# A change to a kernel

A Trainium2 kernel in raw Bass. Each change is traced through the code before it is run; then its result is given, and at the end why.

## The inputs

From the reference program:

~~~python
D_MODEL = 1024
BATCH = 1
SEQ = 256
DEPTH = 2
EPS = 1e-6
D_FF = -(-8 * D_MODEL // (3 * 256)) * 256
POOL_WINDOWS = (2, 4, 8, 16)
POOL_WIDTH = D_MODEL // 2
POOL_GROUP = POOL_WIDTH // len(POOL_WINDOWS)
HGRN_HEADS = 4
HGRN_DK = 128
HGRN_DV = (D_MODEL // 2) // HGRN_HEADS
HGRN_CHUNK = 64
HGRN_KW = HGRN_HEADS * HGRN_DK
HGRN_VW = HGRN_HEADS * HGRN_DV
HYB_IN = POOL_WIDTH + 2 * HGRN_KW + 2 * HGRN_VW
HYB_OUT = POOL_WIDTH + HGRN_VW
DIL_GROUPS = ((128, 1), (512, 4), (2048, 16))
ATT_HEADS_PER_GROUP = 8
ATT_HEAD_DIM = 64
ATT_GROUP_WIDTH = ATT_HEADS_PER_GROUP * ATT_HEAD_DIM
N_ATT_HEADS = len(DIL_GROUPS) * ATT_HEADS_PER_GROUP
ATT_QKV = 3 * len(DIL_GROUPS) * ATT_GROUP_WIDTH
ATT_OUT = ATT_GROUP_WIDTH
REL_BUCKETS = 32
REL_MAX_DIST = 2048
N_HYB = (DEPTH + 1) // 2
N_ATT = DEPTH // 2
D_MIX = D_MODEL
FOX_HEADS = 8
FOX_HEAD_DIM = 64
FOX_WIDTH = FOX_HEADS * FOX_HEAD_DIM
Q_BLOCK = 128
S5_WIDTH = D_MIX - FOX_WIDTH
S5_GROUP = 16
S5_STATE = 64
def setup_inputs(seed=0):
    out = dict(first_inputs(seed))
    for name, value in second_inputs(seed + 1).items():
        if name != "x":
            out[name + "_2"] = value
    return out
def setup_inputs(seed=0):
    import zlib
    import numpy as np
    out = dict(_drawn_inputs(seed))
    spreads = {}
    factors = {'s5_a_re_2': 64.0,
     's5_a_im_2': 33.464,
     's5_log_dt_2': 41.136,
     's5_b_re_2': 40.496,
     's5_b_im_2': 38.424,
     's5_c_re_2': 51.176,
     's5_c_im_2': 43.112,
     's5_b_glu_2': 52.529,
     'mlstm_conv_b_2': 27.375,
     'mlstm_i_bias_2': 36.987,
     'moe_b_group_2': 22.079,
     'moe_b_expert_2': 26.955}
    for name, (base, spread) in spreads.items():
        noise = np.random.default_rng([zlib.crc32(name.encode()), seed]).standard_normal(out[name].shape)
        drawn = base * np.exp(spread * noise) if base else spread * noise
        out[name] = jnp.asarray(drawn.astype(out[name].dtype))
    for name, factor in factors.items():
        out[name] = (out[name] * factor).astype(out[name].dtype)
    return out
~~~

## The kernel

This version passes the check below. Parts that the changes do not touch are left out, as marked.

~~~python
import math
from contextlib import ExitStack
import numpy as np
import concourse.bass as bass
from concourse import mybir
ALU = mybir.AluOpType
ACTF = mybir.ActivationFunctionType
F32 = mybir.dt.float32
F32R = mybir.dt.float32r
I32 = mybir.dt.int32
AX = mybir.AxisListType
P = 128
S = 256
D = 1024
# ... lines 15 to 47 left out
def weight_plan():
    out, first = [], {}
# ... lines 50 to 66 left out
    def rows(name, count):
        for i in range(count):
            d(name, (0,), i * P)
    for l in range(2):
        first["hyb" if l == 0 else "att"] = len(out)
        if l == 0:
            cols("hyb_w_in", (0, 10))
            rows("hyb_w_out", 8)
        else:
# ... lines 76 to 88 left out
            rows("att_w_out", 4)
        first["ffn", l] = len(out)
# ... lines 91 to 93 left out
    for l in range(2):
        first["fox" if l == 0 else "mls"] = len(out)
        if l == 0:
            cols("even_w_in_2", (1544, 2), (0, 1), (512, 1), (1024, 1), (256, 1), (768, 1), (1280, 1))
            rows("even_w_out_2", 8)
        else:
            for kind, pair in MLS_ORDER:
                cols("odd_w_in_2", (1024 * "qkvo".index(kind) + pair * 256, 1))
            rows("odd_w_out_2", 8)
        first["moe", l] = len(out)
# ... lines 104 to 110 left out
    return out, first
# ... lines 112 to 139 left out
            at = FIRST["att"] + 2
        pieces = {3: (12, 12, 13, 13, 16, 17, 17, 18), 4: (22, 22, 22, 22, 23, 24, 25, 26)}.get(p, range(at, at + 8))
        for k in range(8):
            if 8 * p + k not in ADA_BEHIND_LEVELS:
                step.setdefault(pieces[k], []).append(8 * p + k)
        last = pieces[7]
        if part == 2 and p != 3:
            last = max(last, FIRST[STAGES[n]] + ROWS_LOADED + 8)
        total[last + 1] = p
        if p != 3:
            end[last + (3 if p < 5 else 4)] = p
        at = last + (4 if p < 5 else 5)
    return step, total, end
# ... lines 153 to 160 stand in the diff
    place, count, before, load = [], [], [], {}
    times, last = {}, {}
    for x in range(96):
        if x < 16:
            i = x
        elif x < 24:
            i = (0, 1, 11, 12, 17, 16, 15, 11)[x - 16]
        elif x < 32:
            i = (0, 1, 16, 15, 18, 19, 20, 21)[x % 8]
        elif x < 40:
            i = (0, 1, 18, 28, 29, 19, 20, 21)[x % 8]
        elif x < 80:
            i = (0, 1, 22, 23, 24, 25, 26, 27)[x % 8]
        else:
            i = x % 2
        times[i] = times.get(i, 0) + 1
        place.append(i)
        count.append(times[i])
        before.append(last.get(i))
        if x >= 20:
            early = piece[x] - (9 if 24 <= x < 28 else 3 if 28 <= x < 32 else 8 if 32 <= x < 40 else 6)
            if 22 <= i < 28:
                early = max(early, FIRST["ffn", 0])
            load.setdefault(max(early, piece.get(before[x], 0)), []).append(x)
        last[i] = x
    return place, count, before, load
ADA_PLACE, ADA_COUNT, ADA_BEFORE, ADA_LOAD = ada_places()
def raw_plan():
    place, count, before = [], [], []
    last, times, near, far = {}, {}, 0, 0
    for n, (_, kind, _, _, _) in enumerate(PLAN):
        if kind in "mn":
            x = far % (NRAW + NFAR)
            far += 1
        else:
            x = near % NRAW
            near, far = near + 1, 0
        place.append(x)
        times[x] = times.get(x, 0) + 1
        count.append(times[x])
        before.append(last.get(x))
        last[x] = n
    return place, count, before
# ... lines 204 to 206 left out
        self.sem, self.n = sem, 0
class Own:
    def __init__(self, e, sig):
        self.e, self.sig, self.last = e, sig, None
    def __call__(self, ins, sig=None):
        sig = sig or self.sig
# ... lines 213 to 216 left out
    def frees(self, ins, u):
        sem, n = u.free
        ins.then_inc(sem, 1)
        self.last = (sem, n)
        return self.last
    def wait(self, at=None):
        sem, n = at or self.last
# ... lines 224 to 226 left out
        self.b, self.fill, self.free, self.before, self.piece = b, fill, free, before, piece
class Ring:
    def __init__(self, base, fill, free):
        self.base, self.fill, self.free = base, fill, free
        size = len(fill)
        self.i, self.filled, self.freed, self.prior, self.uses = 0, [0] * size, [0] * size, [None] * size, {}
# ... lines 233 to 236 left out
        before = []
# ... lines 238 to 251 left out
        self.uses[tag] = u
# ... lines 253 to 257 left out
def rep(ap, n):
    return ap.unsqueeze(1).to_broadcast([ap.shape[0], n, ap.shape[1]])
def wide(ap, n):
    return ap.unsqueeze(2).to_broadcast([ap.shape[0], ap.shape[1], n])
# ... lines 262 to 269 left out
def build(nc, a, out):
    ctx = ExitStack()
    with ctx:
        def sb(name, cols, dt=F32):
            return ctx.enter_context(nc.sbuf_tensor(name, [P, cols], dt))
# ... lines 275 to 280 left out
        def sig(name):
            return Sig(ctx.enter_context(nc.semaphore(name)))
        PSA = ctx.enter_context(nc.psum_tensor("PSA", [P, 2048], F32))
        PSB = ctx.enter_context(nc.psum_tensor("PSB", [P, 2048], F32))
# ... lines 285 to 291 left out
        ACC = sb("ACC", 1024)
        AD = sb("AD", 2048)
# ... lines 294 to 297 left out
        RS = sb("RS", 1024)
        WR = sb("WR", NRAW * 1024)
        WH = sb("WH", NSPLIT * 1024, F32R)
        WL = sb("WL", NSPLIT * 1024, F32R)
        ARR = rounded("ARR", ARENA)
        AR = sb("AR", ARENA)
        MC = sb("MC", 168)
        SM = sb("SM", 800)
        CT = sb("CT", CN)
        PR = sb("PR", PN)
        scratch = nc.dram_tensor("bias_rows", [24, 384], F32, kind="Internal")
        s_in, s_x, s_invc, s_poolw, s_aux = (sig(f"s_{n}_landed") for n in ("in", "x", "invc", "poolw", "aux"))
        s_brow, s_btab, s_foxg, s_mlsg = (sig(f"s_{n}_landed") for n in ("brow", "btab", "foxg", "mlsg"))
        s_glu, s_out, s_gate, s_lnrow = (sig(f"s_{n}_landed") for n in ("glu", "out", "gaterow", "lnrow"))
# ... lines 312 to 318 stand in the diff
        s_gh, s_gl = sig("s_gh_made"), sig("s_gl_made")
        ring = Ring(0, [sig(f"s_bank{i}_filled").sem for i in range(4)], [sig(f"s_bank{i}_free").sem for i in range(4)])
        pring = Ring(6, [sig(f"s_bank{i}_filled").sem for i in (6, 7)], [sig(f"s_bank{i}_free").sem for i in (6, 7)])
        gring = Ring(4, [sig(f"s_bank{i}_filled").sem for i in (4, 5)], [sig(f"s_bank{i}_free").sem for i in (4, 5)])
        def ada_ring(p):
            return pring if p < 2 else gring if p == 3 else ring
        def par(name, a0=0, n=None, p=P):
            at, w = PO[name]
            n = w - a0 if n is None else n
            return PR[0:p, at + a0:at + a0 + n]
        def cst(name, a0=0, n=None, p=P):
            at, w = CO[name]
            n = w - a0 if n is None else n
            return CT[0:p, at + a0:at + a0 + n]
        ident, onesd = cst("ident"), cst("onesd")
        xh, xl = v3(XH[:, :], 8), v3(XL[:, :], 8)
        gh, gl = v3(GH[:, :], 8), v3(GL[:, :], 8)
        t2 = v3(T2[:, :], 8)
# ... lines 337 to 343 stand in the diff
            o = (b % 4) * 512
            return t[p0:p0 + p, o + lo:o + hi]
        def quarter(t, b):
            return t[:, 512 * b:512 * b + 512]
        def score_at(u, qt):
            return u.b * 512 + (0 if qt else 256)
        def row_of(i, k):
            return ident[0:k, i:i + 1].to_broadcast([k, P])
        def raw_slot(n):
            x = RAW_PLACE[n]
            return WR[:, x * 1024:x * 1024 + 1024] if x < NRAW else eraw[x - NRAW]
        def hi_slot(n):
            return WH[:, n % NSPLIT * 1024:n % NSPLIT * 1024 + 1024]
# ... lines 357 to 359 left out
        def used(n):
            stage = sum(1 for x in ends if x <= n)
# ... lines 362 to 369 left out
        STAGE = {n: i for i, n in enumerate(FIRST)}
        SPLIT = {n: i for i, n in enumerate(x for x in FIRST if x[0] != "moe")}
# ... lines 372 to 381 left out
        ada_at = [AD[:, 1024 * i:1024 * i + 1024] for i in range(2)]
        ada_at += [AR[:, x:x + 1024] for x in range(2048, 15360, 1024)] + [T1[:, 0:1024]]
        ada_at += [YH, AR[:, 13824:14848]]
        ada_at += [AR[:, x:x + 1024] for x in range(1024, 5120, 1024)]
        ada_at += [AR[:, x:x + 1024] for x in range(7168, 13312, 1024)]
        ada_at += [AR[:, x:x + 1024] for x in (0, 5376)]
        accs = (ACC[:, :], AR[:, 1024:2048])
# ... lines 389 to 413 left out
        sHr, Nn = v3(RS[:, :], 4), v3(ACC[:, :], 4)
# ... lines 415 to 422 left out
        mnm, mem = SM[:, 500:532], SM[:, 532:564]
        mden, mrd = SM[:, 564:580], SM[:, 580:596]
# ... lines 425 to 438 left out
        def small(n):
            sm_at[0] += n
            return SM[:, sm_at[0] - n:sm_at[0]]
        rl = v3(SM[:, 600:640], 2)
# ... lines 443 to 445 left out
        r_order, r_mg = small(4), small(2)
        r_sel, r_es = v4(small(32), 2, 4), v3(small(8), 2)
        r_e1, r_o2, r_l2 = small(2), v3(small(8), 2), v3(small(8), 2)
        r_e2, r_p2, r_w1, r_w2 = small(2), small(2), small(2), small(2)
        sm_at[0] = 64
        r_c, r_zero, r_end, r_base, r_le = (small(4) for _ in range(5))
        r_qq, r_q, r_a, r_tf = v3(small(8), 2), small(2), small(1), small(NJOB)
        etab = [small(8) for _ in range(2)]
        eshare_at = sm_at[0]
        eshare = v4(small(32), 2, 4)
        ecount = [eshare[:, 0, 0, :]] + [small(4) for _ in range(NJOB - 2)] + [eshare[:, 1, 3, :]]
        r_tile, r_job = small(NJOB).bitcast(I32), small(NJOB).bitcast(I32)
        assert sm_at[0] <= 448, sm_at
# ... lines 459 to 464 stand in the diff
        s_neg, s_exp, s_val, s_td = (sig(f"s_{n}_made") for n in ("neg", "exp", "val", "td"))
        s_s5a, s_s5d, s_s5b, s_s5p = sig("s_s5_act"), sig("s_s5_dve"), sig("s_s5_blk"), sig("s_s5_pool")
        s_trig, s_ang, s_grot, s_ys = (sig(f"s_{n}_made") for n in ("trig", "ang", "grot", "ys"))
        s_rows = sig("s_headrows_made")
        s_lsa, s_lsd, s_cpos = sig("s_logsig_act"), sig("s_logsig_dve"), sig("s_cpos_made")
        s_glua, s_pad, s_conv, s_silu = (sig(f"s_{n}_made") for n in ("glua", "pad", "conv", "silu"))
        s_md, s_msb, s_mg, s_mh = (sig(f"s_{n}_made") for n in ("mdec", "msb", "mg", "mh"))
        s_open = sig("s_gates_open")
        s_rd, s_ra = sig("s_route_dve"), sig("s_route_act")
        s_s5r = sig("s_s5_read")
        s_ot, s_rx, s_glum, s_em = (sig(f"s_{n}_made") for n in ("ot", "route", "glum", "em"))
        s_eol = sig("s_eout_low_made")
        s_ta, s_lg, s_upa = (sig(f"s_{n}_made") for n in ("first_t2", "logits", "first_upd"))
# ... lines 478 to 486 left out
        def _(e):
            taken = [0]
            def mm(o, l, r, start, stop, skip=False):
                return e.matmul(o, l, r, start=start, stop=stop, skip_group_check=skip)
# ... lines 491 to 493 left out
                return e.matmul(o, ll, rh, start=False, stop=stop, skip_group_check=True)
            def use(tag, k=1, of=ring, fill=None, free=None):
                u = of.take(tag, taken[0] - 1, k, fill, free)
                for sem, n in u.before:
                    e.wait_ge(sem, n)
                return u
            def busy(count):
                prior = ring.prior[ring.i]
                if prior:
                    e.wait_ge(*prior)
                for _ in range(count):
                    mm(bank(ring.base + ring.i, 0, 256), ident, cst("hm", 0, 256), True, True)
            def ada_total(p):
# ... lines 507 to 513 stand in the diff
                else:
# ... lines 515 to 522 stand in the diff
                e.wait_ge(s_lo.sem, n + 1)
                return n, hi_slot(n), lo_slot(n)
            def half_of_features(u, half, stage):
                n, h, l = piece()
                h, l = v3(h, 4), v3(l, 4)
                for f in range(2):
                    for k in range(4):
                        kk = 4 * half + k
                        if n - FIRST[stage] < 2 and f == 0:
                            e.wait_ge(s_xl.sem, 8 * SPLIT[stage] + kk + 1)
                        t = mm3(bank(u.b, f * 256, f * 256 + 256), h[:, k, f * P:(f + 1) * P],
                                l[:, k, f * P:(f + 1) * P], xh[:, kk, :], xl[:, kk, :],
                                half == f == k == 0, kk == 7)
                t.then_inc(used(n)[0], 1)
            def features(tag, stage, free=None):
                u = use(tag, fill=used(taken[0] + 1), free=free)
# ... lines 539 to 541 left out
            def column(tag, stage):
                u = use(tag, fill=used(taken[0]))
# ... lines 544 to 561 left out
            def tokens(tag):
                u = use(tag, fill=used(taken[0] + 1))
# ... lines 564 to 566 left out
            def down(i, made, first, last, bank_of=lambda b: 4 + b):
                n, h, l = piece()
                e.wait_ge(s_gl.sem, made)
                for b in range(4):
                    ts, fs = slice(b // 2 * P, b // 2 * P + P), slice(b % 2 * 512, b % 2 * 512 + 512)
                    t = mm3(bank(bank_of(b)), gh[:, i, ts], gl[:, i, ts], h[:, fs], l[:, fs], first, last)
# ... lines 573 to 576 left out
            def down_by_tiles(rows, made, last, bank_of=lambda b: 4 + b):
                ps = []
                for m in range(2):
                    ts = slice(m * P, m * P + P)
                    for x, i in enumerate(rows):
                        end = last and x == len(rows) - 1
# ... lines 583 to 594 left out
            def into_features(stage, src, by, ready, each=1):
                st = STAGE[stage]
                for j in range(8):
                    o = j % each * 256
                    if o == 0:
                        u = use(("tp", st, j), free=(s_t2.sem, 8 * st + j + each))
# ... lines 601 to 614 left out
            def layer_norm(k):
                st = STAGE[STAGES[5 + k]]
                for m in range(2):
                    each = 2 if m else 4
                    for j in range(0, 8, each):
                        u = use(("tp", st, m, j),
# ... lines 621 to 631 left out
            def layer_norm_and_logits(k):
# ... lines 633 to 635 left out
                for m in range(2):
                    each = 4 if k and m == 0 else 2
                    for j in range(0, 8, each):
                        u = use(("tp", st, m, j),
# ... lines 640 to 657 left out
            def turn(i, src, n, made):
                u = use(("pt", i), 1 if n <= 4 else 2, of=pring)
# ... lines 660 to 663 left out
            def turn_out(stage, src, tiles):
                us = [use((stage, "tf", f), free=(s_gl.sem, GLB[stage] + f // 2 + 1)) for f in range(0, 4, 2)]
# ... lines 666 to 676 left out
            shifts = use(("ada", 1), of=pring)
            e.wait_ge(s_csil.sem, 1)
            for x in ADA_BY_PE:
                if x == ADA_BY_PE[2]:
                    pre(0)
                if x == ADA_BY_PE[3]:
                    ada_total(0)
                e.wait_ge(s_ada[ADA_PLACE[x]].sem, 16 * ADA_COUNT[x])
                for f in range(8):
                    mm(bank(shifts.b, f, f + 1), ada_at[ADA_PLACE[x]][:, f * P:(f + 1) * P], csil[:, x - 8:x - 7],
                       x == ADA_BY_PE[0] and f == 0, False, skip=True)
            e.wait_ge(s_adastep.sem, ada_count(15))
            for f in range(8):
                t = mm(bank(shifts.b, f, f + 1), accs[1][:, f * P:(f + 1) * P], onesd[:, 0:1], False, f == 7, skip=True)
# ... lines 691 to 699 left out
            for s in range(2):
                u = use(("pp", s))
# ... lines 702 to 706 left out
            def level(li):
                e.wait_ge(s_lev.sem, li + 1)
                for half in range(2):
                    u = use(("lev", li, half), of=pring if li % 2 else ring)
# ... lines 711 to 715 left out
            for s in range(2):
                u = use(("v", s), fill=used(taken[0] + 1))
# ... lines 718 to 722 left out
            for s in range(2):
                u = use(("g", s), fill=used(taken[0] + 1))
# ... lines 725 to 730 left out
            u = use("cross")
# ... lines 732 to 735 left out
            u = use("o", 2)
# ... lines 737 to 746 left out
            e.wait_ge(*gring.uses["ada", 3].free)
            down(0, 1, True, False)
            u = use("ss")
# ... lines 750 to 755 left out
            u = use("rb", 2, free=(s_yh.sem, 1))
# ... lines 757 to 779 left out
            def bias_rows(at):
                if at == 4:
                    u = use("brow")
# ... lines 783 to 792 left out
            def att_scores(i):
# ... lines 794 to 798 left out
                u = use(("as", i), 2)
                at = score_at(u, qt)
                for g in (0, 2, 1) if qt else (0, 1, 2):
                    tile, o = g * 4 + h // 2, (h + g // 2) % 2 * 64
                    t = mm(PSA[:, at + g * n:at + g * n + n],
                           aqf[o:o + 64, tile, qt * P:qt * P + P], akf[o:o + 64, tile, 0:n], True, True, skip=True)
# ... lines 805 to 840 left out
            def s5_blocks(at):
                for k, (where, src) in enumerate(((15, lambda r, i: blk[:, r * 512 + i * P:r * 512 + i * P + P]),
                                                  (27, lambda r, i: v4(blk, 2, 4)[:, r, i, :]))):
                    if at == where:
                        e.wait_ge(s_s5b.sem, 1 + k)
                        for r in range(2):
                            u = use(("s5t", k, r))
# ... lines 848 to 853 left out
            u = use("fgate")
# ... lines 855 to 859 left out
            def s5_in(i):
                for pair in range(2):
                    us = [use(("s5b", i, 2 * pair + x)) for x in range(2)]
                    for r in range(2):
                        for x, u in enumerate(us):
                            rows = slice(64 * pair + 32 * x, 64 * pair + 32 * x + 32)
                            t = mm(bank(u.b, r * 256, r * 256 + 256), BT[r][rows, i, :], fuf[rows, i, :], True, True)
                            if r:
                                t.then_inc(u.fill[0], 1)
            def s5_out(i):
                u = use(("s5y", i))
                e.wait_ge(s_grot.sem, i + 1)
                for x, (r, src) in enumerate(((0, sHr), (0, Nn), (1, sC[i]), (1, sS[i]))):
                    for jj in range(4):
                        t = mm(bank(u.b, 0, 256, p=32, p0=32 * jj), CTt[r][:, i, 32 * jj:32 * jj + 32], src[:, jj, :],
                               x == 0, x == 3, skip=True)
# ... lines 876 to 896 left out
            def fox_scores(i):
# ... lines 898 to 901 left out
                u = use(("fs", i), free=(s_exp.sem, 16 + i + 1))
                mm(bank(u.b, n - P, n), ident, cst("causal"), True, False, skip=True)
                t = mm(bank(u.b, 0, n), fq_at[h % 2][:, h // 2, qt * P:qt * P + P], fk_at[h % 2][:, h // 2, 0:n],
                       False, True, skip=True)
# ... lines 906 to 929 left out
            def gate_units(us, ks):
                for s, u in enumerate(us):
                    for f in range(2):
                        for k in ks:
                            ff = 2 * s + f
                            t = mm(bank(u.b, f * 256, f * 256 + 256), glu[k // 2][:, k % 2, ff * P:ff * P + P],
                                   YS[:, k, :], k == f == 0, k == 3, skip=True)
# ... lines 937 to 940 left out
            us = [use(("glu", s)) for s in range(2)]
# ... lines 942 to 951 left out
            def ranks(l):
                busy(2)
                u = use((("moe", l), "ranks"))
# ... lines 955 to 961 left out
            def gather(l, tile):
                u = use((("moe", l), "in", tile), 2, free=(s_xlj.sem, 4 * l + 2 * tile + 2))
# ... lines 964 to 970 left out
            def places(l, tile):
                u = use((("moe", l), "places", tile), 2)
# ... lines 973 to 978 left out
            def moe(l):
# ... lines 980 to 997 left out
                def turn_product(i):
                    u = use((stage, "turned", i), free=(s_gl.sem, GLB[stage] + i + 1))
# ... lines 1000 to 1021 left out
                def open_back(b):
                    use((stage, "back", b), fill=(s_y.sem, 4 * STAGE[stage] + b + 1),
                        free=(s_v.sem, 4 * (2 * l + 1) + b + 1))
                def put_back(b, jobs):
                    u = ring.uses[stage, "back", b]
                    for j in jobs:
                        for low, made in enumerate((s_eout, s_eol)):
                            e.wait_ge(made.sem, 2 * NJOB * l + 2 * j + b % 2 + 1)
                            t = mm(bank(u.b), eperm[j][:, b // 2 * P:b // 2 * P + P], quarter(eouts[j][low], b % 2),
                                   j == low == 0, low == 1 and j == NJOB - 1, skip=True)
# ... lines 1032 to 1037 left out
                for i in range(NTURN + 1):
                    j, x = divmod(i, 4)
                    if i < NTURN:
                        u = use((stage, "gu", i), fill=used(taken[0] + 3))
# ... lines 1042 to 1071 left out
            u = use("mgate", free=(s_mg.sem, 2))
# ... lines 1073 to 1077 left out
            def mls_project(kind, p, half):
                if half == 0:
                    free = (s_pad.sem, 4 * p + 2 * "qk".index(kind) + 2) if kind in "qk" else None
                    u = use(("m" + kind, p), fill=used(taken[0] + 1), free=free)
# ... lines 1082 to 1087 left out
            def mls_scores(i):
# ... lines 1089 to 1092 left out
                u = use(("ms", i))
                mm(bank(u.b, 0, n), mqk[0][:, h, qt * P:qt * P + P], mqk[1][:, h, 0:n], True, True)
                mm(bank(u.b, 256 + n - P, 256 + n), ident, cst("causal"), True, False, skip=True)
                t = mm(bank(u.b, 256, 256 + n), row_of(h, 8), mg[:, 0:n], False, True, skip=True)
# ... lines 1097 to 1113 left out
            u = use("mgt")
# ... lines 1115 to 1122 left out
            for i in range(18):
                if i < 16:
                    mls_scores(i)
                if i == 16:
                    for b in range(4):
                        use(("mdown", b), fill=(s_y.sem, 4 * STAGE["mls"] + b + 1), free=(s_v.sem, 8 + b + 1))
# ... lines 1129 to 1143 left out
        def _(e):
# ... lines 1145 to 1150 left out
            def hi_to(n):
                while high[0] <= min(n, KNOWN[known[0]]):
# ... lines 1153 to 1158 left out
                    A(e.copy(hi_slot(m), raw_slot(m)), s_hi)
            def filled(u):
                if u.piece >= 0:
                    hi_to(u.piece + LOOK)
                e.wait_ge(*u.fill)
# ... lines 1164 to 1191 left out
            def layer_norm_by_tiles(k):
                hi_to(ends[4 + k] - 1 + LOOK)
                st = STAGE[STAGES[5 + k]] if k < 3 else None
                def squares(m):
                    e.wait_ge(s_mu.sem, 2 * k + m + 1)
                    square(PSB[:, m * 1024:m * 1024 + 1024], XT[:, m * 1024:m * 1024 + 1024], st_ln[:, 8 + m:9 + m],
# ... lines 1198 to 1208 left out
                if k % 2 == 0:
                    for j in range(k + 2, 8):
                        keep(0, j, k + 2)
                if k == 1:
                    for j in range(8):
                        keep(0, j, 4)
                if k < 3:
                    for j in range(8):
                        keep(1, j)
            def keep_turned(i, n, dst, val):
                u = pring.uses["pt", i]
                filled(u)
                if i % 16 >= 2:
# ... lines 1222 to 1227 stand in the diff
                    filled(u)
                    A(e.copy(gh[:, f:f + 2, :], v3(bank(u.b), 2)), s_gh)
            e.wait_ge(s_in.sem, 32)
            A(act(csil, par("c"), ACTF.Silu), s_csil)
            e.wait_ge(s_e0.sem, 1)
            A(act(h_e0, h_e0, ACTF.Exp), s_ahyb)
            e.wait_ge(s_x.sem, 32)
            pre(0)
            for s in range(2):
# ... lines 1237 to 1242 stand in the diff
                act(Fh[:, s * 512:(s + 1) * 512], bank(u.b), ACTF.Sigmoid)
                A.frees(act(Kh[:, s * 512:(s + 1) * 512], bank(u.b), ACTF.Sigmoid, scale=-1.0), u)
            for s in range(2):
                u = ring.uses["pp", s]
                filled(u)
                act(YP[:, 2 * s, :], bank(u.b, 0, 256), ACTF.Copy, scale=par("pscale", 2 * s, 1))
                A.frees(act(YP[:, 2 * s + 1, :], bank(u.b, 256, 512), ACTF.Copy, scale=par("pscale", 2 * s + 1, 1)), u)
            A.wait()
            A(e.copy(gh[:, 0:4, :], YP), s_gh)
# ... lines 1252 to 1261 stand in the diff
            filled(u)
            A.frees(e.copy(A2, v3(bank(u.b), 4)), u)
            u = ring.uses["o"]
            filled(u)
            A(act(T1[:, 0:1024], PSA[:, u.b * 512:u.b * 512 + 1024], ACTF.Square), s_sqh)
            hi_to(ring.uses["rb"].piece + LOOK)
            e.wait_ge(s_yh.sem, 1)
            for x in (4, 6):
                A(e.copy(gh[:, x:x + 2, :], v3(YH, 4)[:, x - 4:x - 2, :]), s_gh)
            post(0, "hyb")
            pre(1)
            def gate(stage, i):
                u = ring.uses[stage, "g", i]
# ... lines 1275 to 1277 left out
                A.frees(act(tmps[STAGE[stage]][i % 2], v3(bank(u.b), 2), ACTF.Silu), u)
            def high_of(stage, i):
# ... lines 1280 to 1285 left out
                A(e.copy(gh[:, 2 * (i % 2):2 * (i % 2) + 2, :], tmps[STAGE[stage]][i % 2]), s_gh)
# ... lines 1287 to 1291 left out
            def query(p, g):
                u = ring.uses["q", p, g]
                filled(u)
                A.frees(act(aqf[:, g * 4 + p, :], bank(u.b, 0, 256), ACTF.Copy, scale=0.125), u)
# ... lines 1296 to 1315 left out
            for i in range(NF):
# ... lines 1317 to 1327 left out
                for k, where, dst in ((0, 5, BT), (1, 9, CTt)):
                    if i == where:
                        for r in range(2):
                            u = ring.uses["s5t", k, r]
                            filled(u)
                            e.wait_ge(s_adastep.sem, ada_count(95))
                            A.frees(e.copy(dst[r], v3(bank(u.b), 4)), u)
# ... lines 1335 to 1342 left out
            for x in (GHF, GLF):
                A(act(v3(x[:, :], 16), ident.unsqueeze(1).to_broadcast([P, 16, P]), ACTF.Copy, scale=0.0))
            for j in range(8):
                u = ring.uses["tp", STAGE["fox"], j]
                filled(u)
                A(e.copy(t2[:, j, :], bank(u.b, 0, 256)), s_t2)
# ... lines 1349 to 1353 left out
            def s5_in(i):
                for jj in range(4):
# ... lines 1356 to 1359 left out
                    e.copy(Br[:, jj, :], bank(u.b, 0, 256))
                    A.frees(e.copy(Bi[:, jj, :], bank(u.b, 256, 512)), u)
            def head_rows(dst, src):
                for x in range(2):
                    o = 64 - 64 * x
                    A(e.copy(dst[x][o:o + 8, :, :], src(x)), s_rows)
            A.wait()
            head_rows(fq_at, lambda x: ident[0:8, x:8:2].unsqueeze(2).to_broadcast([8, 4, 256]))
            filled(ring.uses["fgate"])
            log_sigmoid(0, fcw)
            def keep_projected(name, half, dst):
                u = ring.uses[name, half]
                filled(u)
                if name in ("fq", "fk"):
                    for x in range(2):
                        here = slice(64 * x, 64 * x + 64)
                        t = act(dst[x][here, 2 * half:2 * half + 2, :], v3(bank(u.b, p=64, p0=64 * x), 2), ACTF.Copy,
                                scale=0.125 if name == "fq" else 1.0)
                        if x:
                            A.frees(t, u)
                elif name == "fv":
                    A.frees(e.copy(dst[:, :, half * 256:half * 256 + 256], v3(bank(u.b), 2)), u)
                else:
                    A.frees(e.copy(dst[:, 2 * half:2 * half + 2, :], v3(bank(u.b), 2)), u)
# ... lines 1384 to 1388 left out
            head_rows(fk_at, lambda x: fcf.unsqueeze(1).to_broadcast([8, 4, 256]))
# ... lines 1390 to 1422 left out
            for s in range(2):
# ... lines 1424 to 1426 left out
                A.frees(act(fqf[:, 2 * s + 1, :], bank(u.b, 256, 512), ACTF.Sigmoid, bias=par("bglu", 2 * s + 1, 1)), u)
            for s in range(2):
                e.wait_ge(s_glum.sem, s + 1)
                A(e.copy(gh[:, 4 + 2 * s:6 + 2 * s, :], fqf[:, 2 * s:2 * s + 2, :]), s_gh)
            layer_norm_by_tiles(0)
            def moe(l):
                stage = ("moe", l)
                def gathered(tile):
                    u = ring.uses[stage, "in", tile]
                    filled(u)
                    for half in range(2):
                        A(e.copy(xh[:, 4 * half:4 * half + 4, tile * P:tile * P + P], v3(bank(u.b + half), 4)), s_xhj)
                def placed(tile):
                    u = ring.uses[stage, "places", tile]
                    filled(u)
                    A(e.copy(eperm[tile * (NJOB - 1)], bank(u.b, 0, 256)))
                    A.frees(e.copy(etab[tile], bank(u.b, 256, 264)), u)
                tile_of = {}
                def mixed(j):
                    e.wait_ge(s_xlj.sem, 4 * l + 4)
                    tile = tile_of[j] = e.value_load(r_tile[0:1, j:j + 1], min_val=0, max_val=1)
                    for dst, src in zip(emix[(j - 1) % 2], (xh, xl)):
                        A(e.copy(dst, src[:, :, bass.ds(tile * P, P)]), s_mix)
                def shared(j):
                    e.wait_ge(s_share.sem, 2 * l + 2)
                    tile = tile_of[j]
                    A(e.copy(ecount[j], SM[:, bass.ds(tile * 12 + (eshare_at + 4 * j), 4)]), s_ecount)
                    A.wait()
                    A(e.copy(eperm[j], ARR[:, bass.ds(tile * (256 * (NJOB - 1)) + eperm_at, 256)]))
                def keep_sums(j):
                    n = FIRST[stage] + 24 * j + (27 if j < NJOB - 1 else 23)
                    hi_to(n + LOOK)
                    for half in range(2):
# ... lines 1460 to 1463 left out
                        A(e.copy(quarter(eouts[j][0], half), bank(4 + 2 * (j % 2) + half)), s_eout)
                for m in range(2):
# ... lines 1466 to 1470 left out
                    A(e.copy(v3(T1[:, tile], 8), XT[:, tile].rearrange("p (q k) -> p k q", k=8)), s_xp)
# ... lines 1472 to 1479 left out
                for i in range(NTURN + 1):
                    j, x = divmod(i, 4)
                    if i:
# ... lines 1483 to 1485 left out
                        A(e.copy(gh[:, g:g + 2, 0:P], v3(bank(u.b, 0, 256), 2)), s_gh)
# ... lines 1487 to 1506 left out
            def pad(p, kind):
                u = ring.uses["m" + "qk"[kind], p]
                filled(u)
                for x in range(2):
# ... lines 1511 to 1513 left out
                    A(e.copy(mpad[c % 4][:, 3:259], bank(u.b, x * 256, x * 256 + 256)), s_pad)
# ... lines 1515 to 1520 left out
            def keep_gates(p):
                u = ring.uses["mo", p]
                filled(u)
                A.frees(e.copy(mog[:, 2 * p:2 * p + 2, :], v3(bank(u.b), 2)), u)
# ... lines 1525 to 1527 left out
            def high_of_heads(a_, b_):
                e.wait_ge(s_mh.sem, b_ // 2)
                A(e.copy(gh[:, a_:b_, :], mog[:, a_:b_, :]), s_gh)
# ... lines 1531 to 1576 left out
        def _(e):
# ... lines 1578 to 1580 left out
            def ts(o, i, s1, s2, op0, op1=None):
                if op1 is None:
                    return e.tensor_scalar(o, i, s1, None, op0)
                return e.tensor_scalar(o, i, s1, s2, op0, op1)
            def stt(o, i, s, j, op0, op1):
                return e.scalar_tensor_tensor(out=o, in0=i, scalar=s, in1=j, op0=op0, op1=op1)
            def tt(o, i, j, op):
                return e.tensor_tensor(o, i, j, op)
            def red(o, i, op):
                return e.tensor_reduce(o, i, AX.X, op)
            def scan(o, x, y, op0, op1):
                return e.tensor_tensor_scan(o, x, y, 0.0, op0, op1)
            def lo_to(n):
                while low[0] <= min(n, KNOWN[known[0]]):
                    m = low[0]
                    low[0] += 1
# ... lines 1597 to 1603 stand in the diff
                        next(g, None)
            def filled(u):
                if u.piece >= 0:
                    lo_to(u.piece + LOOK)
                e.wait_ge(*u.fill)
            def stage_done(stage, j):
                lo_to(ends[STAGE[stage]] - 2 + LOOK)
                e.wait_ge(s_y.sem, 4 * STAGE[stage] + j + 1)
            def ada_step(x):
                p, k = divmod(x, 8)
                i = ADA_PLACE[x]
                acc, w = accs[p == 1], ada_at[i]
                e.wait_ge(s_ada[i].sem, 16 * ADA_COUNT[x])
                if k == 0:
                    V(ts(acc, w, csil_d[:, 0:1], None, ALU.mult), s_adastep)
                else:
                    e.wait_ge(s_adastep.sem, ada_count(x) - 1)
                    V(stt(acc, w, csil_d[:, k:k + 1], acc, ALU.mult, ALU.add), s_adastep)
            def ada_end(p):
# ... lines 1623 to 1625 left out
                if part == 2:
                    e.wait_ge(s_gate.sem, 48 * (n + 1))
                    V.wait()
                    ps, o = (PSA if u.b < 4 else PSB), u.b % 4 * 512
                    V.frees(tt(RS[:, :], ps[:, o:o + 1024], RS[:, :], ALU.add), u)
# ... lines 1631 to 1635 left out
                V.frees(tt(m, bank(u.b, 0, 8), par("adab", n * 24 + part * 8, 8), ALU.add), u)
# ... lines 1637 to 1725 left out
            def mean(m):
# ... lines 1727 to 1730 left out
                V(ts(nmu[:, m:m + 1], mu[:, m:m + 1], -1.0 / D, None, ALU.mult))
                V(ts(scaled[:, m:m + 1], mu[:, m:m + 1], -1.0 / (32.0 * D), None, ALU.mult), s_mu)
# ... lines 1733 to 1768 left out
                    finished(1)
                    return
                if k == 1:
                    split_features(5 + k)
                    later.append(normed(k, y))
                    return
                rest = normed(k, y)
                for _ in range(3):
                    next(rest)
                later.append(rest)
            def low_of(made, a_, b_, src):
                e.wait_ge(s_gh.sem, made)
                V(tt(gl[:, a_:b_, :], src, gh[:, a_:b_, :].bitcast(F32), ALU.subtract), s_gl)
# ... lines 1782 to 1787 stand in the diff
                ada_step(x)
            diagonals(rms(st_pre, 4))
            for x in range(4, 12):
                ada_step(x)
            ada_end(0)
            ada_end(1)
            lo_to(0)
            split_features(0)
            V(e.memset(U[:, :, 0:16], 0.0))
            e.wait_ge(s_ahyb.sem, 1)
            V(e.reciprocal(h_lb, h_e0))
            V.wait()
            V(tt(h_lb, h_lb, h_e0, ALU.mult))
            V.wait()
# ... lines 1802 to 1806 left out
            for s in range(2):
                u = ring.uses["u", s]
                filled(u)
                V.frees(e.tensor_copy(U[:, 2 * s:2 * s + 2, 16:272], v3(bank(u.b), 2)), u)
            V.wait()
            def pooling():
# ... lines 1813 to 1825 left out
                for g, wsrc in enumerate((w2, w4, w8, w2)):
# ... lines 1827 to 1850 left out
            for li, h in enumerate(levels):
# ... lines 1852 to 1870 left out
                for half, u in enumerate(us):
                    dst = Am[:, 4 * half:4 * half + 4, :]
                    if h == 0:
                        V.frees(tt(dst, v3(bank(u.b), 4), rep(ident, 4), ALU.mult), u)
                    else:
                        mask = cst("hm", (li - 1) * P, P).bitcast(I32)
                        V.frees(e.copy_predicated(dst, rep(mask, 4), v3(bank(u.b), 4)), u)
            ada_end(3)
            for x in ADA_BEHIND_LEVELS:
                ada_step(x)
# ... lines 1881 to 1883 left out
            V.frees(ts(v, bank(ss.b, 0, 256, p=4), 1e-6, None, ALU.add), ss)
            rsqrt(v, y, t, s_rh)
            e.wait_ge(*ring.uses["g", 1].free)
            V.frees(stt(YH, PSA[:, o.b * 512:o.b * 512 + 1024], par("onorm"), Sg, ALU.mult, ALU.mult), o)
# ... lines 1888 to 1892 left out
            for k, x in enumerate((4, 6)):
# ... lines 1894 to 1896 left out
            def product(stage, i):
# ... lines 1898 to 1901 left out
                V.frees(tt(tmp, tmp, v3(bank(u.b), 2), ALU.mult), u)
            def low_of_product(stage, i):
                low_of(GLB[stage] + i + 1, 2 * (i % 2), 2 * (i % 2) + 2, tmps[STAGE[stage]][i % 2])
            for i in range(NF):
                product(("ffn", 0), i)
                low_of_product(("ffn", 0), i)
                if i == 1:
                    u = ring.uses["brow"]
                    filled(u)
                    V.frees(tt(brow, bank(u.b, 0, 384, p=24), aux2[0:24, 384:768], ALU.add), u)
# ... lines 1912 to 1931 left out
            def key_or_value(kind, x, g):
                u = ring.uses[kind, x, g]
                filled(u)
                if kind == "k":
                    V.frees(e.tensor_copy(akf[:, g * 4 + x, :], bank(u.b, 0, 256)), u)
                else:
                    c = g * 512 + x * 256
                    V.frees(e.tensor_copy(avt[:, :, c:c + 256], v3(bank(u.b), 2)), u)
# ... lines 1940 to 1943 left out
            for i in range(16):
# ... lines 1945 to 1953 left out
                V.frees(tt(v3(sbf, 3), v3(PSA[:, at:at + 3 * n], 3), bias_of(h, n), ALU.add), u)
# ... lines 1955 to 1999 left out
            def s5_setup():
# ... lines 2001 to 2059 left out
                for r, nm in enumerate(("cre", "cim")):
# ... lines 2061 to 2085 left out
            V.frees(ts(fcf, bank(u.b, 0, 256, p=8), par("fb", 0, 1, p=8), None, ALU.add), u)
# ... lines 2087 to 2093 left out
            def s5_skip(i):
                u = ring.uses["s5y", i]
                filled(u)
                V.frees(stt(YS[:, i, :], fuf[:, i, :], par("s5d", i, 1), bank(u.b, 0, 256), ALU.mult, ALU.add), u)
            def s5_states():
                mag = s5c[1]
                e.wait_ge(s_trig.sem, 4)
                for i in range(4):
# ... lines 2102 to 2118 left out
                    for jj in range(4):
                        m = mag[:, 4 * i + jj:4 * i + jj + 1].to_broadcast([P, 256])
# ... lines 2121 to 2163 left out
            def route(l):
# ... lines 2165 to 2178 left out
                V(ts(upper, cst("causal"), 0.0, 1.0 / D, ALU.is_lt, ALU.mult))
# ... lines 2180 to 2195 left out
                V(ts(r_le, r_end, 127.5 / D, None, ALU.is_le))
                V.wait()
                V.frees(stt(r_qq, rep(r_base, 2), 1.0, v3(bank(u.b, 4, 12), 2), ALU.mult, ALU.add), u)
# ... lines 2199 to 2204 left out
                V(ts(r_q, r_q, float(D), None, ALU.mult))
# ... lines 2206 to 2252 left out
            def gathered(l, tile):
                u = ring.uses[("moe", l), "in", tile]
                filled(u)
                for half in range(2):
                    e.wait_ge(s_xhj.sem, 4 * l + 2 * tile + half + 1)
                    xs = (slice(None), slice(4 * half, 4 * half + 4), slice(tile * P, tile * P + P))
                    V(tt(xl[xs], v3(bank(u.b + half), 4), xh[xs].bitcast(F32), ALU.subtract), s_xlj)
# ... lines 2260 to 2271 left out
            def moe(l):
                stage = ("moe", l)
                route(l)
                for i in range(NTURN + 1):
# ... lines 2276 to 2283 left out
                    if i < NTURN:
# ... lines 2285 to 2292 left out
                        V.frees(stt(etmp[i % 2], etmp[i % 2], ecount[j][:, x:x + 1], bank(u.b, 256, 512),
# ... lines 2294 to 2314 left out
            def keep_values(p):
                u = ring.uses["mv", p]
                filled(u)
                V.frees(e.tensor_copy(mvt[:, :, p * 256:p * 256 + 256], v3(bank(u.b), 2)), u)
# ... lines 2319 to 2321 left out
            V(e.tensor_copy(mg, bank(u.b, 0, 256, p=8, p0=32)), s_mg)
# ... lines 2323 to 2341 left out
            V.frees(ts(mnm, bank(u.b, 0, 32), -1.0, None, ALU.mult), u)
# ... lines 2343 to 2347 left out
            for i in range(16):
# ... lines 2349 to 2356 left out
                V.frees(e.scalar_tensor_tensor(out=sbf, in0=bank(u.b, 0, n), scalar=128.0 ** -0.5,
# ... lines 2358 to 2391 left out
        def _(e):
            def load_raw(n):
# ... lines 2394 to 2402 left out
                elif kind in "mn":
# ... lines 2404 to 2409 left out
                elif kind == "n":
                    e.dma_start(dst, m.rearrange("o p n -> (o p) n")[half * P:half * P + P, :]).then_inc(landed.sem, 16)
                elif kind == "c":
                    e.dma_start(v3(dst, 8), m[:, c:c + P].rearrange("(k p) n -> p k n", p=P)).then_inc(landed.sem, 16)
                elif kind == "k":
                    e.dma_start(v3(dst, 4), m[half * 512:half * 512 + 512, c:c + 256].rearrange(
                        "(k p) n -> p k n", p=P)).then_inc(landed.sem, 16)
                else:
                    e.dma_start(dst, m[c:c + P, 0:1024]).then_inc(landed.sem, 16)
            groups = {}
            def group_of(l, j):
                if (l, j) not in groups:
                    if j == 1:
                        e.wait_ge(s_gam.sem, l + 1)
                    groups[l, j] = e.value_load(r_job[0:1, j:j + 1], min_val=0, max_val=3)
                return groups[l, j]
            def load_ada(x):
                n, part = ADA_PARTS[x // 8]
# ... lines 2428 to 2433 stand in the diff
                    e.wait_ge(s_dif.sem, 1)
                elif i == 29:
                    e.wait_ge(s_gh.sem, 1)
                elif i >= 22:
                    e.wait_ge(s_y.sem, 4)
                e.dma_start(ada_at[i], a["ada_w"][n // 2, n % 2][k * P:(k + 1) * P, part * 1024:(part + 1) * 1024]).then_inc(
                    s_ada[i].sem, 16)
            def row(dst, r, at, landed):
                n = dst.shape[1]
                e.dma_start(dst, a["rows"][r:r + 1, at:at + n].to_broadcast([P, n])).then_inc(landed.sem, 16)
            def gate_rows(n):
                e.wait_ge(s_xl.sem, 8 * (n + 1))
                row(RS[:, :], n, 0, s_gate)
# ... lines 2447 to 2507 left out
def shape_constants():
# ... lines 2509 to 2514 left out
    put("onesd", 1.0 / D)
# ... lines 2516 to 2544 left out
def kernel(**inputs):
# ... lines 2546 to 2587 left out
    rows = np.concatenate([f["ada_b"].reshape(4, 3, D)[:, 2], f["norm_post"].reshape(4, D),
                           f["ln_g_2"].reshape(4, D), f["ln_b_2"].reshape(4, D)])
    arrays = {"rows": np.ascontiguousarray(rows), "params": pr, "consts": ct, "aux": ax, "x": np.ascontiguousarray(f["x"].reshape(S, D))}
# ... lines 2591 to 2593 left out
    qkv = f["att_w_qkv"].copy()
# ... lines 2595 to 2600 left out
    out = nc.dram_tensor("out_x", (S, D), F32, kind="ExternalOutput").ap()
    build(nc, aps, out)
    r = run_bass_kernel_spmd(nc, [arrays], core_ids=[0])
    return r.results[0]["out_x"].reshape(1, S, D)
~~~

## The check

Each version is built for the chip and then run in the instruction-level simulator with its race detector on. The run must end, and the outputs must be finite and agree with the reference within bounds. A version can fail by a data race, a semaphore race, a deadlock, NaN or inf, wrong values, a read of memory that it has not written, or a refusal by the build. The simulator fills memory that was never written with NaN and refuses most reads of bytes that still belong to an earlier tile.

## Change 1, to the kernel above

~~~diff
--- before.py
+++ after.py
@@ -153,8 +153,10 @@
 ADA_STEP, ADA_TOTAL, ADA_END = ada_plan()
 ADA_FIRST = (0, 1, 12, 2, 3, 4, 13, 5, 6, 7, 14, 8, 9, 15, 10, 11)
 ADA_BY_PE = (12, 13, 14, 15)
+ADA_ROWS = {4: range(16, 20), 8: range(20, 24), 12: range(24, 28), 18: range(28, 32)}
+ADA_TILED = range(16, 32)
 def ada_count(x):
-    return x + 1 - sum(1 for y in ADA_BY_PE if y <= x)
+    return x + 1 - sum(1 for y in (*ADA_BY_PE, *ADA_TILED) if y <= x)
 def ada_places():
     piece = {x: n for n, xs in ADA_STEP.items() for x in xs}
     piece.update((x, 22) for x in ADA_BEHIND_LEVELS)
@@ -312,7 +314,7 @@
         s_raw = [sig(f"s_raw{i}_landed") for i in range(NRAW + NFAR)]
         s_ada = [sig(f"s_ada{i}_landed") for i in range(30)]
         s_hi, s_lo, s_used = sig("s_hi_made"), sig("s_lo_made"), sig("s_piece_used")
-        s_adastep = sig("s_ada_step")
+        s_adastep, s_adarow = sig("s_ada_step"), sig("s_ada_row_read")
         s_act, s_dve, s_pool = sig("s_act_step"), sig("s_dve_step"), sig("s_pool_step")
         s_sq, s_t2, s_xl, s_diag, s_mu = (sig(f"s_{n}_made") for n in ("sq", "t2", "xl", "diag", "mu"))
         s_xn, s_v, s_y, s_upd, s_fin = (sig(f"s_{n}_made") for n in ("xn", "v", "y", "upd", "fin"))
@@ -337,7 +339,7 @@
         junk, diag = T2[:, :], v3(T2[:, 1792:2048], 2)
         post_row = (T1[:, 1536:2048], T2[:, 1536:2048])
         ln_g, ln_b = AD[:, 0:1024], AD[:, 1024:2048]
-        csil, csil_d = SM[:, 8:16], SM[:, 0:8]
+        csil, csil_d, csil_r = SM[:, 8:16], SM[:, 0:8], SM[:, 32:40]
         st_post, st_pre, st_ln = (MC[:, 96 + 24 * i:120 + 24 * i] for i in range(3))
         def bank(b, lo=0, hi=512, p=P, p0=0):
             t = PSA if b < 4 else PSB
@@ -459,6 +461,7 @@
         mx, den, rd = SM[:, 448:464], SM[:, 464:480], SM[:, 480:496]
         brow = SM[0:24, 64:448]
         h_lb, h_om, h_e0 = SM[:, 16:20], SM[:, 20:24], SM[:, 24:28]
+        s_csilr = sig("s_csil_rows_made")
         s_csil, s_dif, s_lev, s_sqh = (sig(f"s_{n}_made") for n in ("csil", "dif", "level", "sqh"))
         s_rh, s_yh, s_e0, s_gates = (sig(f"s_{n}_made") for n in ("rh", "yh", "e0", "gates"))
         s_ahyb, s_brows = sig("s_hyb_act"), sig("s_brow_made")
@@ -507,7 +510,10 @@
                 n, part = ADA_PARTS[p]
                 acc = accs[p == 1]
                 u = use(("ada", p), 2 if part == 2 else 1, of=ada_ring(p))
-                e.wait_ge(s_adastep.sem, ada_count(8 * p + 7))
+                if 8 * p in ADA_TILED:
+                    e.wait_ge(*gring.uses["rows", p].free)
+                else:
+                    e.wait_ge(s_adastep.sem, ada_count(8 * p + 7))
                 if part == 2:
                     for half in range(2):
                         t = mm(bank(u.b + half), onesd, acc[:, half * 512:half * 512 + 512], True, True)
@@ -515,8 +521,25 @@
                     for f in range(8):
                         t = mm(bank(u.b, f, f + 1), acc[:, f * P:(f + 1) * P], onesd[:, 0:1], True, True)
                 t.then_inc(u.fill[0], 1)
+            def ada_rows(xs):
+                p = xs[0] // 8
+                first = xs[0] % 8 == 0
+                if first:
+                    use(("rows", p), 2, of=gring, fill=(s_adarow.sem, 8 * (p - 1)))
+                u = gring.uses["rows", p]
+                for half in range(2):
+                    for j, x in enumerate(xs):
+                        if half == 0:
+                            e.wait_ge(s_ada[ADA_PLACE[x]].sem, 16 * ADA_COUNT[x])
+                        t = mm(bank(u.b + half, 0, 512, p=32, p0=32 * j),
+                               csil_r[:, x % 8:x % 8 + 1].to_broadcast([P, 32]),
+                               ada_at[ADA_PLACE[x]][:, half * 512:half * 512 + 512], first, not first, skip=True)
+                        if half:
+                            t.then_inc(s_adarow.sem, 1)
             def piece():
                 n = taken[0]
+                if n in ADA_ROWS:
+                    ada_rows(ADA_ROWS[n])
                 if n in ADA_TOTAL:
                     ada_total(ADA_TOTAL[n])
                 taken[0] += 1
@@ -1222,6 +1245,10 @@
                     e.wait_ge(s_val.sem, val)
                 o = (u.b - 4) * 512
                 e.copy(dst[:, 0:n * P], PSB[:, o:o + n * P]).then_inc(u.free[0], 1)
+            def keep_rows(p):
+                u = gring.uses["rows", p]
+                filled(u)
+                A.frees(e.copy(ACC[:, :], PSB[:, 0:1024]), u)
             def high_out(stage):
                 for f in range(0, 4, 2):
                     u = ring.uses[stage, "tf", f]
@@ -1237,6 +1264,7 @@
                 u = ring.uses["q", s]
                 filled(u)
                 A.frees(act(Qh[:, s * 512:(s + 1) * 512], bank(u.b), ACTF.Silu), u)
+            keep_rows(2)
             for s in range(2):
                 u = ring.uses["f", s]
                 filled(u)
@@ -1252,10 +1280,11 @@
             for s in range(2):
                 u = ring.uses["v", s]
                 filled(u)
-                e.wait_ge(s_adastep.sem, ada_count(23))
                 A.frees(e.copy(hVt[:, :, s * 256:(s + 1) * 256], v3(bank(u.b), 2)), u)
             for s in range(2):
                 u = ring.uses["g", s]
+                if s:
+                    keep_rows(3)
                 filled(u)
                 A.frees(act(Sg[:, s * 512:(s + 1) * 512], bank(u.b), ACTF.Silu), u)
             u = ring.uses["cross"]
@@ -1597,7 +1626,8 @@
                     e.wait_ge(s_hi.sem, m + 1)
                     V(tt(lo_slot(m), raw_slot(m), hi_slot(m).bitcast(F32), ALU.subtract), s_lo)
                     for x in ADA_STEP.get(m, ()):
-                        ada_step(x)
+                        if x not in ADA_TILED:
+                            ada_step(x)
                     if m in ADA_END:
                         ada_end(ADA_END[m])
                     for g in meanwhile:
@@ -1782,6 +1812,7 @@
             e.wait_ge(s_in.sem, 32)
             e.wait_ge(s_csil.sem, 1)
             V(ts(csil_d, csil, float(D), None, ALU.mult))
+            V(ts(csil_r, csil, D / 32.0, None, ALU.mult), s_csilr)
             V(tt(h_e0, par("lbl"), par("lbl"), ALU.subtract), s_e0)
             V.wait()
             for x in range(4):
@@ -2428,6 +2459,8 @@
                 k, i = x % 8, ADA_PLACE[x]
                 if ADA_BEFORE[x] in ADA_BY_PE:
                     e.wait_ge(s_xl.sem, 8)
+                elif ADA_BEFORE[x] in ADA_TILED:
+                    e.wait_ge(s_adarow.sem, ADA_BEFORE[x] - 15)
                 elif ADA_BEFORE[x] is not None:
                     e.wait_ge(s_adastep.sem, ada_count(ADA_BEFORE[x]))
                 elif 18 <= i < 22 or i == 28:
~~~

### Trace

1. The hunks in order.
 - Plan: `ADA_ROWS` gives x=16..31 to PE at pieces 4, 8, 12, 18; `ada_count` drops those x.
 - Semaphores: `s_adarow`, `s_csilr`. Buffer: `csil_r` = SM 32:40.
 - `ada_total`: for p=2, 3 it waits on the free of gring `("rows", p)`.
 - `ada_rows`: matmuls into banks 4 and 5, four 32-partition strips.
 - ACT: `keep_rows(2)` after q, `keep_rows(3)` before g1; the `ada_count(23)` wait before the v copies goes.
 - DVE: tiled x skipped; `csil_r` made.
 - DMA: `load_ada` waits on `s_adarow` where the previous tile in the place is tiled.

2. Arithmetic. `csil_r` is csil·D/32. Strip j holds 32 equal rows, the sum over two k tiles (16+j and 20+j). The total multiplies by onesd = 1/D over 128 partitions: 32·(D/32)/D = 1 per k. This matches the old csil·D route, so the values agree.

3. Accumulation bits. For x=16..19 start is true, once per bank and strip. The Trainium skill (PSUM) states that a first matmul clears the bits of its bank only on the quadrants it writes. Strips at 0, 32, 64 and 96 are separate quadrants, so x=17 does not disturb x=16. Calls at pieces 8 and 18 add with start false. The output is [32, 512] fp32, exactly one bank, and K=128. The operands are legal.

4. Does anything order `csil_r` before PE reads it? No line waits on `s_csilr`. DVE writes it before `V.wait()` and all ada steps; PE has already done `e.wait_ge(s_adastep.sem, ada_count(15))`, which is 16-4 = 12. ada_step increments come behind a wait on `s_e0`, later in the strict FIFO of DVE. The write is covered. Any other users of SM 32:40 would be in lines left out.

5. Counts. Each x increments `s_adarow` once, in half 1, so after x the value is x-15. The rows fills are 8 for p=2 and 16 for p=3: correct. All increments come from PE, in order.

6. ACC. `keep_rows(2)` writes ACC after `s_adarow` 8; PE read ACC for total 0 earlier in its own order, and matmuls complete in order. `keep_rows(3)` waits 16, from piece 18; total 2 must precede it on PE. PE reads ACC for a total only after the rows free. The ACC accesses close.

7. The removed `ada_count(23)` wait protected the hVt bytes. ACT passes `keep_rows(2)`, hence x=16..23 read by PE, before the v loop. That removal is covered.

8. Can ACT and PE block each other? The hybrid input has 20 pieces: u 0..3, q 4..7, f 8..11, v 12..15, g 16..19. Rows 3 ends at piece 18, the first of g1, and ACT asks for it after g0 (pieces 16, 17). PE then needs its free at total 3, piece 19. ACT does not need g1 first. No cycle between these two.

9. Now the DMA queue. `load_raw` and `load_ada` live in one engine block. The key of a load is `max(early, piece.get(before[x], 0))`. For p=3 the pieces are (12,12,13,13,16,17,17,18), so piece[28]=16. x=34 has place 18 ((0,1,18,...)[2]), the place of x=28, so before[34]=28. early is 22-8=14, and the key is max(14, 16) = 16.

10. What does the key mean? The driving loop is left out. The printed clues: with places 22..27 the key is at least `FIRST["ffn", 0]` = 28, and the first load into such a place waits `s_y` 4, which needs all of pieces 20..27. The `piece.get(before[x])` term equally makes a load wait until the piece beside which DVE read the old tile has been issued. Both read as an index of raw loads with no look-ahead: raw 16, then ada loads of key 16, then raw 17.

11. Under the old code, load 34 at key 16 waited for DVE's step 28, done right after the low part of piece 16. Raw 16 was enough.

12. Under the new code load 34 waits `s_adarow >= 28-15 = 13`. The value after piece 12's call is 12. The thirteenth increment is made only in `ada_rows(28..31)` when `n` is 18. PE reaches n=18 after taking pieces 16 and 17, and taking 17 ends in `e.wait_ge(s_lo.sem, 18)`. The low part of 17 needs raw 17 landed.

13. So the DMA queue stands at load 34 waiting for PE at 18, PE stands at piece 17 waiting for lo 17, and DVE and ACT wait for raw 17, which is queued behind load 34. Does another queue issue raw 17? Nothing printed does. x=37 (key 17, before 29) would need 14 in the same way; raw 17 would by then be issued and it would be harmless.

14. The same question on earlier loads: x=24 has early 12-9=3 and needs PE at n=4, pieces 0..3 only, which key 3 satisfies. x=26 and x=27 need PE at n=8, hence raw 7, while their keys are max(4, piece[21]) and max(4, piece[22]); the start of p=2's range is left out, so these may block too. x=32 has key 14 and needs n=12: safe. `ada_places` was not altered for the PE timing.

15. Bank check of gring: rows 2, rows 3 and ("ada", 3) take banks 4, 5 in turn with free waits; `down` waits on the last free. No conflict appears.

16. Weighing: values, accumulation bits and ACC ordering hold. The load order keyed to DVE's old piece is the weak place: if the left-out loop issues raw n and then the ada loads of key n, x=34 closes a cycle on every schedule. A long enough look-ahead of raw pieces would open that cycle. The forecast is a hang, with the unseen loop as the doubt.

Verdict before the run: it deadlocks (chance of passing: 36 in 100).

### Result

The version passed the check.

## Why change 1 passed

A near version deadlocked:

~~~text
DeadlockException: Deadlock detected!
simulate(): machine quiescent with 7 timeline(s) still parked — deadlock:
  Core 0: SP is stuck at I-16437 (DMACopy, kernel.py:2477): s_ada_row_read (Sem158) is 14 and must be >= 15. Everything found on this core that adds to it has run; PE I-740 (Matmult, kernel.py:496) is the last in program order.
  Core 0: PL is stuck at I-16320 (Memset, kernel.py:2426): s_y_made (Sem169) is 0 and must be >= 12. PE I-973 (Matmult, kernel.py:500) would add 1, but comes 69 instructions after I-898, where PE is stuck; 31 more instructions would add to it.
[cut]
~~~

From that version to this one:

~~~diff
--- before.py
+++ after.py
@@ -188,7 +188,4 @@
     return place, count, before, load
 ADA_PLACE, ADA_COUNT, ADA_BEFORE, ADA_LOAD = ada_places()
-def rows_read(x):
-    y = x - 16
-    return y + 1 - y // 8
 def raw_plan():
     place, count, before = [], [], []
@@ -529,5 +526,5 @@
                 first = xs[0] % 8 == 0
                 if first:
-                    use(("rows", p), 2, of=gring)
+                    use(("rows", p), 2, of=gring, fill=(s_adarow.sem, 8 * (p - 1)))
                 u = gring.uses["rows", p]
                 for half in range(2):
@@ -538,8 +535,6 @@
                                csil_r[:, x % 8:x % 8 + 1].to_broadcast([P, 32]),
                                ada_at[ADA_PLACE[x]][:, half * 512:half * 512 + 512], first, not first, skip=True)
-                        if half and (first or j < 3):
+                        if half:
                             t.then_inc(s_adarow.sem, 1)
-                if not first:
-                    t.then_inc(u.fill[0], 1)
             def piece():
                 n = taken[0]
@@ -2466,5 +2461,5 @@
                     e.wait_ge(s_xl.sem, 8)
                 elif ADA_BEFORE[x] in ADA_TILED:
-                    e.wait_ge(s_adarow.sem, rows_read(ADA_BEFORE[x]))
+                    e.wait_ge(s_adarow.sem, ADA_BEFORE[x] - 15)
                 elif ADA_BEFORE[x] is not None:
                     e.wait_ge(s_adastep.sem, ada_count(ADA_BEFORE[x]))
~~~

The place that could most easily break is the count that frees an ada tile for reloading. `ada_rows` reads each tile in both halves and increments only `if half:`, so x adds its one after its second read. The Trainium skill says matmuls complete in program order. Four calls of four tiles give 16 increments, and after x the value is x-15. `load_ada` waits for `ADA_BEFORE[x] - 15`. The largest case is x=39 in place 21, whose predecessor is 31: it waits for 16, the last value. The fills 8 and 16 in `use(("rows", p), ...)` are the same count for x=23 and x=31.

The near version sent the last increment of each p to `u.fill[0]`. With `if half and (first or j < 3)` the counter gets 4+3 per p, 14 in all. `rows_read` subtracts `y // 8`, so it gives 8 for x=23, where the value is 7, and 15 for x=31. The message shows this: `s_ada_row_read` "is 14 and must be >= 15", with everything that adds to it already run. SP then stops issuing loads; PE and PL stand parked, likely behind it. The deciding rule, that no wait may exceed the increments that can reach it, comes from the code and the message.

On a chip. No chip run of this version is shown, and a pass in the simulator leaves that open.

The trace in hindsight. Step 10 went wrong: "Both read as an index of raw loads with no look-ahead". That meaning was assumed, and steps 11 to 13 built a cycle on it. The numbers for x=34 are right: key 16, predecessor 28, a wait for 13 that only the call at piece 18 meets. What is printed shows no order between that load and raw 17, so the cycle was a condition and not a finding. Step 16 said so itself, yet forecast the hang. The pass shows that no such cycle closed in this program.

Step 5 had the right count but never carried it to the largest wait, x=39 against 31, which gives 16 of 16. That comparison shows from printed lines that no wait on `s_adarow` exceeds its total; it does not settle the order of the loads. Steps 2, 3 and 7 stand. Step 4's order also stands: `V.wait()` follows the `csil_r` write, and no printed line waits on `s_csilr`. The possible block of x=26 and x=27 in step 14 did not occur either.

To carry over. When reads move to another engine under a new counter, count every increment that reaches it, leaving out those diverted to a fill semaphore, and compare each wait, the last tile's above all, with the value at that tile. A cycle that needs an assumed order of loads is a doubt and not a forecast.
